# A change to a kernel

A Trainium2 kernel in raw Bass. Each change is traced through the code before it is run; then its result is given, and at the end why.

## The inputs

From the reference program:

~~~python
D_MODEL = 1024
BATCH = 1
SEQ = 1024
DEPTH = 1
DEC_BATCH = 8
DEC_SEQ = 1
PAST_LEN = 1024
PAGE_SIZE = 128
DA_HEADS = 4
DA_QK_DIM = 64
DA_V_DIM = 2 * DA_QK_DIM
FX_HEADS = 8
FX_DIM = 64
DA_Q_COLS = DA_HEADS * 2 * DA_QK_DIM
DA_K_COLS = DA_HEADS * 2 * DA_QK_DIM
DA_V_COLS = DA_HEADS * DA_V_DIM
FX_COLS = FX_HEADS * FX_DIM
D_IN = DA_Q_COLS + DA_K_COLS + DA_V_COLS + 3 * FX_COLS + FX_HEADS
MIX_WIDTH = DA_HEADS * DA_V_DIM + FX_HEADS * FX_DIM
D_FF = 2816
CONV_W = 3
ROPE_THETA = 10000.0
Q_BLOCK = 128
NORM_EPS = 1e-6
kernel_name = "hymba_diff_fox_convffn_step"
_drawn_inputs = setup_inputs
def setup_inputs(seed: int = 0) -> dict:
    key = jax.random.key(seed)
    ks = iter(jax.random.split(key, 40))
    f32 = jnp.float32
    nrm = lambda shape, s=1.0: jax.random.normal(next(ks), shape, f32) * s
    n_pages = PAST_LEN // PAGE_SIZE
    n_pool = (DEC_BATCH * n_pages * 5) // 4
    perm = jax.random.permutation(next(ks), n_pool)[:DEC_BATCH * n_pages]
    page_table = perm.reshape(DEC_BATCH, n_pages).astype(jnp.int32)
    return {
        "x_prompt": nrm((BATCH, SEQ, D_MODEL)),
        "x_sample": nrm((DEC_BATCH, DEC_SEQ, D_MODEL)),
        "cache_diff_k": nrm((DEPTH, n_pool, PAGE_SIZE, DA_HEADS, 2 * DA_QK_DIM)),
        "cache_diff_v": nrm((DEPTH, n_pool, PAGE_SIZE, DA_HEADS, DA_V_DIM)),
        "cache_fox_k": nrm((DEPTH, n_pool, PAGE_SIZE, FX_HEADS, FX_DIM)),
        "cache_fox_v": nrm((DEPTH, n_pool, PAGE_SIZE, FX_HEADS, FX_DIM)),
        "cache_fox_logf": jax.nn.log_sigmoid(3.0 + nrm((DEPTH, n_pool, PAGE_SIZE, FX_HEADS))),
        "state_ffn_conv": nrm((DEPTH, DEC_BATCH, CONV_W - 1, D_FF)),
        "page_table": page_table,
        "attn_pre_g": 1.0 + nrm((DEPTH, D_MODEL), 0.02),
        "w_in": nrm((DEPTH, D_MODEL, D_IN), D_MODEL ** -0.5),
        "b_f": 3.0 + nrm((DEPTH, FX_HEADS), 0.1),
        "lam_q1": nrm((DEPTH, DA_QK_DIM), 0.1),
        "lam_k1": nrm((DEPTH, DA_QK_DIM), 0.1),
        "lam_q2": nrm((DEPTH, DA_QK_DIM), 0.1),
        "lam_k2": nrm((DEPTH, DA_QK_DIM), 0.1),
        "subln_g": 1.0 + nrm((DEPTH, DA_V_DIM), 0.02),
        "w_o": nrm((DEPTH, MIX_WIDTH, D_MODEL), MIX_WIDTH ** -0.5),
        "attn_post_g": 1.0 + nrm((DEPTH, D_MODEL), 0.02),
        "ffn_pre_g": 1.0 + nrm((DEPTH, D_MODEL), 0.02),
        "w_gate": nrm((DEPTH, D_MODEL, D_FF), D_MODEL ** -0.5),
        "w_up": nrm((DEPTH, D_MODEL, D_FF), D_MODEL ** -0.5),
        "conv_w": nrm((DEPTH, CONV_W, D_FF), CONV_W ** -0.5),
        "conv_b": nrm((DEPTH, D_FF), 0.02),
        "w_down": nrm((DEPTH, D_FF, D_MODEL), D_FF ** -0.5),
        "ffn_post_g": 1.0 + nrm((DEPTH, D_MODEL), 0.02),
    }
def setup_inputs(seed=0):
    import zlib
    import numpy as np
    out = dict(_drawn_inputs(seed))
    spreads = {}
    factors = {'lam_q2': 8.0,
     'subln_g': 3.59,
     'attn_post_g': 3.51,
     'ffn_pre_g': 2.781,
     'conv_b': 5.025,
     'ffn_post_g': 16.997,
     'cache_fox_logf': 2.99}
    for name, (base, spread) in spreads.items():
        noise = np.random.default_rng([zlib.crc32(name.encode()), seed]).standard_normal(out[name].shape)
        drawn = base * np.exp(spread * noise) if base else spread * noise
        out[name] = __import__('jax').numpy.asarray(drawn.astype(out[name].dtype))
    for name, factor in factors.items():
        out[name] = (out[name] * factor).astype(out[name].dtype)
    return out
~~~

## The kernel

This version passes the check below. Parts that the changes do not touch are left out, as marked.

~~~python
import math
from contextlib import ExitStack
import numpy as np
import concourse.bass as bass
from concourse import mybir
F32 = mybir.dt.float32
F32R = mybir.dt.float32r
BF16 = mybir.dt.bfloat16
I32 = mybir.dt.int32
ALU = mybir.AluOpType
ACT = mybir.ActivationFunctionType
AX = mybir.AxisListType.X
P = 128
# ... lines 14 to 16 left out
NT = SEQ // P
# ... lines 18 to 27 left out
FC = FF // P
# ... lines 29 to 65 left out
    def at(self, off, name, cols, dt=F32):
        assert off + (2 if dt == BF16 else 4) * cols <= 212800, (name, off + 4 * cols)
        key = (off, name, cols, dt)
        if key not in self.made:
            self.made[key] = self._make(off, name, cols, dt)
        return self.made[key]
# ... lines 72 to 74 left out
def view(tensor, **dims):
    names = list(dims)
    return tensor[:, :].rearrange("p (%s) -> p %s" % (" ".join(names), " ".join(names)),
                             **{n: dims[n] for n in names[:-1]})
# ... lines 79 to 85 left out
R_FREE = R_OS + 4 * D
# ... lines 87 to 100 left out
def project(nc, io, place):
# ... lines 102 to 135 left out
    at = view(place.at(o, "a_t", 2 * SEQ), m=2, k=NT, q=P); o += 8 * SEQ
# ... lines 137 to 181 left out
    sem = lambda n: io["ctx"].enter_context(nc.semaphore("a_" + n))
# ... lines 183 to 298 left out
    with nc.Block() as block:
        @block.sync
        def _(sp):
# ... lines 302 to 384 left out
            for J in range(NJ):
# ... lines 386 to 409 left out
                elif 4 <= u < 7 and t == 0:
# ... lines 411 to 452 left out
        def _(pool):
            pool.memset(expo, -0.5).then_inc(zeroed, 1)
            pool.wait_ge(zeroed, 1)
            def split_lo(n):
                pool.wait_ge(w_hi_done, n + 1)
                pool.tensor_tensor(w_lo[:, n % 2, :, :], w_raw[:, n % 2, :, :], w_hi[:, n % 2, :, :].bitcast(F32), ALU.subtract).then_inc(w_lo_done, 1)
            for t in range(NS):
# ... lines 460 to 464 left out
                if t == 2:
                    split_lo(0)
# ... lines 467 to 469 left out
            for n in range(1, MAPS + 3):
                split_lo(n)
# ... lines 472 to 509 left out
            for J in range(NJ):
                u, t = unit(J), tile(J)
                n = {1: k_tile(u + 1) + 1, 5: k_tile(u + 2)}.get(t, len(TILES))
                if n < len(TILES):
                    split_lo(n)
# ... lines 515 to 547 left out
        def _(act):
# ... lines 549 to 565 left out
            def evac(c):
# ... lines 567 to 575 left out
                elif kind == "q":
                    act.activation(qo[:, u, third(i)], src, ACT.Copy, scale=SCALE).then_inc(z_evac, 1)
                elif kind == "k":
# ... lines 579 to 672 left out
            def chunks(part):
                for c, h in part:
# ... lines 675 to 715 left out
        def _(dve):
# ... lines 717 to 865 left out
            for J in range(NJ + 3):
# ... lines 867 to 878 left out
                if J < NJ:
                    for e in soft_at(J):
# ... lines 881 to 885 left out
                        elif e[0] == "mt":
                            row_maximum(e[1])
                        elif e[0] == "nm":
                            shift(e[1])
                        elif e[0] == "ls":
# ... lines 891 to 929 left out
        def _(pe):
# ... lines 931 to 940 left out
            def product(c, half, rows, w, wl, i):
                if half == 0 and c >= chunk_of(MAPS + 2, 0):
                    pe.wait_ge(z_evac, c)
                elif half == 0 and c >= 2:
# ... lines 945 to 1056 left out
            def soft(e):
# ... lines 1058 to 1067 left out
                elif e[0] == "mt":
                    pe.wait_ge(m1_done, e[1] + 1)
                    pe.transpose(bank(e)[0:2 * MAPS, 0:P], m1[:, :], ident[:, :]).then_inc(x_done, 1)
                elif e[0] == "nm":
                    pe.wait_ge(diag_done, e[1] + 1)
                    pe.matmul(bank(e)[:, 0:2 * MAPS], ones_sq[0:2 * MAPS, :], diag[0:2 * MAPS, :], start=True, stop=True).then_inc(x_done, 1)
                elif e[0] == "ls":
                    pe.wait_ge(l_done, DB)
                    dst = bank(e)
                    for b in range(DB):
                        ins = pe.matmul(dst[0:2 * MAPS, b:b + 1], l_parts[:, b, :], ones_sq[:, 0:1], start=True, stop=True)
                    ins.then_inc(x_done, 1)
                else:
                    wait_evacuated(pe, ("ls",))
                    dst = bank(e)
                    pe.transpose(dst[0:DB, 0:2 * MAPS], mx[0:2 * MAPS, :], ident[0:2 * MAPS, 0:2 * MAPS])
                    pe.transpose(dst[0:DB, 2 * MAPS:4 * MAPS], l_sum[0:2 * MAPS, :], ident[0:2 * MAPS, 0:2 * MAPS]).then_inc(x_done, 1)
            def value_page(g):
                b, n = divmod(g, PAGES)
                pe.wait_ge(v_in[g % 2], 32 * (g // 2 + 1))
                if n == 0:
                    pe.wait_ge(e_done, b + 1)
                    if b:
                        pe.wait_ge(od_evac, b)
                for k in range(2):
                    for half in range(2):
                        r, c = 64 * k + 32 * half, k * GRP + half * (GRP // 2)
                        ins = pe.matmul(PS[r:r + 4, 7, 0:GRP // 2], scores[:, b % 3, k, n, 4 * half:4 * half + 4], vpage[:, g % 2, c:c + GRP // 2],
                                        start=n == 0, stop=n == PAGES - 1, skip_group_check=True)
                ins.then_inc(v_used, 1)
            for J in range(NJ + 3):
                before, after = fill(J) if J < NJ else ([], [])
                if J < NJ:
                    scores_of(J)
                if J >= 3 and fox(J - 3):
                    wait_evacuated(pe, ("o", J - 3))
                    pe.transpose(bank(("b", J - 3))[:, 0:P], ot[:, (J - 3) % 2, :], ident[:, :]).then_inc(x_done, 1)
                if 2 <= J < NJ + 2 and fox(J - 2):
                    turn(J - 2, 1)
                for c, half in before:
                    chunk(c, (half,))
                if J < NJ:
                    for e in rows_at(J):
                        turn_rows(e)
                if 2 <= J < NJ + 2:
                    weighted_sum(J - 2)
                if J < NJ:
                    for e in soft_at(J):
                        soft(e)
                    for g in v_pages(J):
                        value_page(g)
                for c, half in after:
                    chunk(c, (half,))
                if 1 <= J <= NJ:
                    turn(J - 1, 0)
def decode(nc, io, place):
    return
# ... lines 1125 to 1131 stand in the diff
SET_BYTES = 8 * SLOTS * 4 * P
R_SETS = R_FREE
R_T = R_SETS + 2 * SET_BYTES
A11, A12, S1, A22, S2, S3, S4 = range(SLOTS)
def ffn_weights(io, place):
    lo_at = [3, 4, 5, 6, 0, 1, 2]
    hi, lo, raw = [], [], []
    for s in range(2):
        o = R_SETS + s * SET_BYTES
        hi.append(view(place.at(o, "wgu_hi", SLOTS * 4 * P, F32R), m=SLOTS, k=4, n=P))
        lo.append(view(place.at(o + SET_BYTES // 2, "wgu_lo", SLOTS * 4 * P, F32R), m=SLOTS, k=4, n=P))
        raw.append(view(place.at(o + SET_BYTES // 2, "wgu_raw", SLOTS * 4 * P), m=SLOTS, k=4, n=P))
    if "gu" not in io:
        io["gu"] = [io["ctx"].enter_context(io["nc"].semaphore("e_" + n)) for n in ("gu_in0", "gu_in1", "gu_hi", "gu_lo")]
    *gu_in, gu_hi, gu_lo = io["gu"]
    def part(slots, f, a, b):
        return slots[f % 2][:, lo_at[a]:lo_at[a] + b - a]
    def load(sp, f, up):
        w = io[("w_gate", "w_up")[up]].rearrange("(k p) n -> p k n", p=P)
        dst = part(raw, f, 2 * up, 2 * up + 2).rearrange("p m k n -> p (m k) n")
        sp.dma_start(dst, w[:, :, f * P:(f + 1) * P]).then_inc(gu_in[f % 2], 16)
    def loaded(eng, f):
        eng.wait_ge(gu_in[f % 2], 32 * (f // 2 + 1))
    def split_hi(act, f, a, b):
        act.activation(hi[f % 2][:, a:b], part(raw, f, a, b), ACT.Copy).then_inc(gu_hi, 1)
    def split_lo(pool, f, a, b):
        pool.tensor_tensor(part(lo, f, a, b), part(raw, f, a, b), hi[f % 2][:, a:b].bitcast(F32), ALU.subtract).then_inc(gu_lo, 1)
    return hi, (lambda f, m: lo[f % 2][:, lo_at[m]]), (lambda f, m: raw[f % 2][:, lo_at[m]]), gu_hi, gu_lo, load, loaded, split_hi, split_lo
def weight_parts(f, n):
    return (2 * f if f < PLAIN else 2 * PLAIN + 3 * (f - PLAIN)) + n + 1
def ffn_product(pe, PS, bank, w_hi, w_lo, ht_hi, ht_lo, f, up, i):
    for k in range(KC):
        m = 2 * up + k // 4
        high, low = w_hi[f % 2][:, m, k % 4, :], w_lo(f, m)[:, k % 4, :]
        for n, (w, a) in enumerate(((high, ht_hi), (high, ht_lo), (low, ht_hi))):
            ins = pe.matmul(PS[:, bank, 0:THIRD], w, a[:, k, i * THIRD:(i + 1) * THIRD],
                            start=(k == 0 and n == 0), stop=(k == KC - 1 and n == 2))
    return ins
def merge(nc, io, place):
    ident = place.at(R_ID, "ident", P)
    ht_hi = view(place.at(R_HI, "ht_hi", KC * TOK, F32R), k=KC, t=TOK)
    ht_lo = view(place.at(R_LO, "ht_lo", KC * TOK, F32R), k=KC, t=TOK)
    osamp = sample_output(place)
    w_raw, w_hi, w_lo = output_weights(place)
    o = R_FREE
    qo = attention_rows(place); o += 4 * MAPS * TOK
    o += 8 * KC * D
    xr = view(place.at(o, "x_residual", 2 * D), s=2, n=D); o += 8 * D
    g_sub = place.at(o, "g_sub", P); o += 4 * P
# ... lines 1181 to 1191 left out
    sem = lambda n: io["ctx"].enter_context(nc.semaphore("c_" + n))
# ... lines 1193 to 1211 left out
    w_ffn_hi, w_ffn_lo, _, gu_hi, gu_lo, load_ffn, loaded, split_ffn_hi, split_ffn_lo = ffn_weights(io, place)
    A, Y, X = 0, 16, 20
    io["row_loads"] = [n + 16 * len(range(s, NS, 2)) * (s < 2) for s, n in enumerate(row_loads)]
    with nc.Block() as block:
# ... lines 1216 to 1237 left out
        def _(pool):
# ... lines 1239 to 1253 left out
            for u in range(NS):
# ... lines 1255 to 1260 left out
                if NT - 2 <= u < NT:
                    up = u - (NT - 2)
                    pool.wait_ge(gu_hi, weight_parts(0, up))
                    split_ffn_lo(pool, 0, 2 * up, 2 * up + 2)
        @block.scalar
        def _(act):
# ... lines 1267 to 1291 left out
            for t in range(NS + 2):
# ... lines 1293 to 1305 left out
                if 0 <= u < NS:
# ... lines 1307 to 1313 left out
                    if NT - 2 <= u < NT:
                        up = u - (NT - 2)
                        loaded(act, 0)
                        split_ffn_hi(act, 0, 2 * up, 2 * up + 2)
        @block.vector
        def _(dve):
# ... lines 1320 to 1347 left out
            for t in range(NS + 2):
# ... lines 1349 to 1355 left out
                elif u >= 0:
# ... lines 1357 to 1374 left out
        def _(pe):
            b = 0
            def turn(t, part):
                nonlocal b
                n = rows(t)
                for half in range(2):
                    if b >= 4:
                        pe.wait_ge(t_lo, b - 3)
                    for k in range(4):
                        ins = pe.transpose(PS[:, 4 + b % 4, k * n:k * n + n], part(4 * half + k), ident[0:n, 0:n])
                    ins.then_inc(t_done, 1)
                    b += 1
            def turn_h(t):
                pe.wait_ge(h_done, t + 1)
                turn(t, lambda c: h[0:rows(t), c * P:(c + 1) * P])
            for t in range(-1, NS + 2):
                if t + 1 < NS:
                    pe.wait_ge(a_norm, 4 * (t + 2))
                    turn(t + 1, lambda c: attn(t + 1, c))
                if 0 <= t < NS:
                    pe.wait_ge(t_lo, a_batch[t] + 2)
                    if t >= 2:
                        pe.wait_ge(y_scaled, t - 1)
                    for half in range(2):
                        if half and t >= 2:
                            turn_h(t - 2)
                        for k in range(KC):
                            if t == 0 and half == 0:
                                pe.wait_ge(w_lo_done, k + 1)
                            for n, (a, w) in enumerate(((ht_hi, w_hi), (ht_hi, w_lo), (ht_lo, w_hi))):
                                ins = pe.matmul(PS[0:rows(t), 2 * (t % 2) + half, :], a[:, k, t * P:t * P + rows(t)],
                                                w[:, k, half * 512:half * 512 + 512],
                                                start=(n == 0 and k == 0), stop=(n == 2 and k == KC - 1))
                    ins.then_inc(b_done, 1)
                if t >= NS:
                    turn_h(t - 2)
                if t == NS:
                    pe.wait_ge(t_lo, h_batch[2 * THIRD // P] + 2)
                    pe.wait_ge(y_scaled, NS - 1)
                    pe.wait_ge(gu_lo, 1)
                    for i in range(2):
                        ffn_product(pe, PS, GATE_BANKS[i], w_ffn_hi, w_ffn_lo, ht_hi, ht_lo, 0, 0, i)
def ffn(nc, io, place):
    ident = place.at(R_ID, "ident", P)
    ht_hi = view(place.at(R_HI, "ht_hi", KC * TOK, F32R), k=KC, t=TOK)
    ht_lo = view(place.at(R_LO, "ht_lo", KC * TOK, F32R), k=KC, t=TOK)
    w_hi, w_lo, w_raw, gu_hi, gu_lo, load_weights, loaded, split_hi, split_lo = ffn_weights(io, place)
    NR = 2 * DB + 4
    NS = NT + 1
    cst = view(place.at(R_SMALL, "conv_consts", FC * NR), f=FC, r=NR)
    tails = view(place.at(R_SMALL + 1792, "gate_tails", FC * (DB + 2)), f=FC, r=DB + 2)
    stat = view(place.at(R_SMALL + 2688, "stat", 4 * 16), k=4, c=16)
    o = R_T
    t_hi = view(place.at(o, "t_hi", 3 * 4 * HALF, F32R), j=3, k=4, t=HALF)
    rows_in = place.at(o, "rows_in", FF); o += 4 * 3 * 4 * HALF
    t_lo = view(place.at(o, "t_lo", 3 * 4 * HALF, F32R), j=3, k=4, t=HALF)
    t_raw = view(place.at(o, "t_raw", 3 * 4 * HALF), j=3, k=4, t=HALF); o += 4 * 3 * 4 * HALF
    R_B = o
    GW = TOK + 8
    gb = view(place.at(o, "gate", 2 * GW), s=2, t=GW); o += 8 * GW
    cbuf = view(place.at(o, "conv", 2 * TOK), s=2, t=TOK); o += 8 * TOK
    ubuf = view(place.at(o, "up", 2 * TOK), s=2, t=TOK); o += 8 * TOK
    p1, u2, u3 = (view(place.at(o + (4 * HALF + 16) * n, name, HALF), s=2, t=PIECE) for n, name in enumerate(("p1", "u2", "u3"))); o += 12 * HALF + 48
    assert o <= 212800, o
    t1_raw = view(place.at(R_SETS + SET_BYTES + 4 * 4 * 4 * P, "t1_raw", 4 * HALF), k=4, t=HALF)
    state = cst[:, :, 0:2 * DB].rearrange("p f (b j) -> p f b j", j=2)
    taps = [cst[:, :, 2 * DB + j] for j in range(3)]
    bias = cst[:, :, 2 * DB + 3]
    NW = 5
    wd_at = lambda s: R_SETS + 8 * D * (s % NW) if s % NW < 2 else R_SETS + SET_BYTES + 8 * D * (s % NW - 2)
    a_at = lambda f: R_SETS + 16 * D + 8 * THIRD * f if f < 4 else R_T + 8 * THIRD * (f - 4)
    wd_hi = [place.at(wd_at(s), "wd_hi", D, F32R) for s in range(NW)]
    wd_lo = [place.at(wd_at(s) + 4 * D, "wd_lo", D, F32R) for s in range(NW)]
    wd_raw = [place.at(wd_at(s) + 4 * D, "wd_raw", D) for s in range(NW)]
    a_hi = [place.at(a_at(f), "act_hi", THIRD, F32R) for f in range(FC)]
    a_lo = [place.at(a_at(f) + 4 * THIRD, "act_lo", THIRD, F32R) for f in range(FC)]
    a_raw = [place.at(a_at(f) + 4 * THIRD, "act_raw", THIRD) for f in range(FC)]
    OS = 4
    acc = view(place.at(0, "acc", KC * TOK), d=KC, t=TOK)
    xr = view(place.at(4 * KC * TOK, "x2_rows", OS * D), s=OS, n=D)
    out = view(place.at(4 * KC * TOK + 4 * OS * D, "out_rows", OS * D), s=OS, n=D)
    sq = place.at(R_B, "y_squares", D)
    g_post = place.at(R_B + 4 * D, "ffn_post", D)
    tail_rows = place.at(R_B + 8 * D, "tail_rows", FF)
    a_dram = nc.dram_tensor("a_dram", (FC, P, TOK), F32).ap()
    PS = io["PS"]
    sem = lambda n: io["ctx"].enter_context(nc.semaphore("e_" + n))
    row_in, stored = io["row_in"], [sem(f"stored{s}") for s in range(OS)]
    a_stored = [sem("a_stored0"), sem("a_stored1")]
    down_in = [sem(f"down_in{s}") for s in range(NW)]
    rows_ready, cst_t, cst_done, zeroed = map(sem, ["rows_ready", "cst_t", "cst_done", "zeroed"])
    plain_done, plain_evac, prod_done, act_done, evac_done = map(
        sem, ["plain_done", "plain_evac", "prod_done", "act_done", "evac_done"])
    sum_step, t_step, t_hi_done = map(sem, ["sum_step", "t_step", "t_hi_done"])
    c_init, conv_done, gelu_done, mul_done, tail_done = map(
        sem, ["c_init", "conv_done", "gelu_done", "mul_done", "tail_done"])
    down_high, down_low, down_done, cell_act, cell_dve = map(sem, ["down_high", "down_low", "down_done", "cell_act", "cell_dve"])
    g_in, tt_done, tt_copy, conv_stored = map(sem, ["g_in", "tt_done", "tt_copy", "conv_stored"])
    t_done, y_sq, y_rstd, n_done, out_early, out_late = map(
        sem, ["t_done", "y_sq", "y_rstd", "n_done", "out_early", "out_late"])
    X, Y, Z = 2, 0, 4
    banks = lambda b: PS[:, b:b + 2, 0:PIECE]
    U2, U3, UP2, UP1, GATE2 = range(5)
    evacs = lambda f, n: 5 * (f - PLAIN) + n + 1
    prods = lambda f, n: 7 * (f - PLAIN) + n + 1
    first_half, second_half = slice(0, HALF), slice(HALF, TOK)
    halves = lambda row: row.rearrange("p (s t) -> p s t", s=2)
    def gate_ready(eng, f):
        if f < PLAIN:
            eng.wait_ge(plain_evac, 6 * f + 3)
        else:
            eng.wait_ge(act_done, 2 * (f - PLAIN) + 2)
            eng.wait_ge(evac_done, evacs(f, GATE2))
    def up_ready(eng, f):
        if f < PLAIN:
            eng.wait_ge(plain_evac, 6 * f + 6)
        else:
            eng.wait_ge(evac_done, evacs(f, UP1))
    def weights_free(eng, f, up):
        if f < 0:
            return
        if f < PLAIN:
            eng.wait_ge(plain_done, 2 * f + up + 1)
        else:
            eng.wait_ge(prod_done, prods(f, (2, 5)[up]))
# ... lines 1500 to 1534 left out
    with nc.Block() as block:
        @block.sync
        def _(sp):
            def load_wd(s):
                if s >= NW:
                    step_ready(sp, s - NW)
                elif s < 2:
# ... lines 1542 to 1566 left out
            sp.dma_start(rows_in[2 * DB:2 * DB + 3, :], io["conv_w"]).then_inc(rows_ready, 16)
            sp.dma_start(rows_in[2 * DB + 3:NR, :], io["conv_b"]).then_inc(rows_ready, 16)
            for up in range(2):
                load_weights(sp, 1, up)
            sp.dma_start(io["o_sconv"][:, 0, :], io["state_ffn_conv"][:, 1, :]).then_inc(conv_stored, 16)
            for f in range(FC):
                if f == FC - 1:
                    for s in range(4):
                        if s < 2:
                            load_wd(s)
                        load_a(s)
                if f:
                    store_a(f - 1)
                if f + 2 < FC:
                    for up in range(2):
                        weights_free(sp, f, up)
                        load_weights(sp, f + 2, up)
            for s in range(2, STEPS):
                if s == 9:
                    store_a(FC - 1)
                load_wd(s)
                if 4 <= s < 3 * FC:
                    load_a(s)
                if s == FC:
                    for n in range(2):
                        sp.wait_ge(a_stored[n], 16 * (FC // 2))
                    sp.wait_ge(tail_done, FC)
                    sp.dma_start(g_post[:, :], io["ffn_post_g"].to_broadcast([P, D])).then_inc(g_in, 16)
                if s == TAIL_STEP + NW + 6:
                    sp.wait_ge(tt_copy, 6)
                    sp.dma_start(io["o_conv"], tail_rows[0:2, :]).then_inc(conv_stored, 16)
                    sp.dma_start(io["o_sconv"][:, 1, :], tail_rows[2:2 + DB, :]).then_inc(conv_stored, 16)
                for t in range(NS):
                    if s == turn_step(t) - 2 and t < OS:
                        load_x2(t)
                    if t < EARLY and s == turn_step(t) + NW + 4:
                        store_y(t)
                        if t + OS < NS:
                            load_x2(t + OS)
            for t in range(EARLY, NS):
                store_y(t)
            sp.wait_ge(conv_stored, 48)
            for s in range(OS):
                sp.wait_ge(stored[s], 16 * ((NS + OS - 1 - s) // OS))
        @block.gpsimd
        def _(pool):
            pool.memset(stat[:, 3, :], -0.5).then_inc(zeroed, 1)
            for s in range(2):
                pool.memset(gb[:, s, 0:2], 0.0).then_inc(zeroed, 1)
            def tail(f):
# ... lines 1617 to 1638 stand in the diff
                pool.tensor_scalar(stat[0:n, 1, t:t + 1], stat[0:n, 0, t:t + 1], 1.0 / D, EPS, ALU.mult, ALU.add).then_inc(y_rstd, 1)
                pool.wait_ge(y_rstd, 2 * t + 1)
                pool.tensor_tensor(stat[0:n, 2, t:t + 1], stat[0:n, 1, t:t + 1], stat[0:n, 3, t:t + 1], ALU.pow).then_inc(y_rstd, 1)
                if t < EARLY:
                    u = t
                    pool.wait_ge(n_done, u + 1)
                    pool.wait_ge(row_in[u % OS], io["row_loads"][u % OS] + 16 * (u // OS + 1))
                    pool.tensor_tensor(out[:, u % OS, :], out[:, u % OS, :], xr[:, u % OS, :], ALU.add).then_inc(out_early, 1)
        @block.scalar
        def _(act):
            def start_conv(f):
                gate_ready(act, f)
                act.wait_ge(cst_done, 1)
                if f >= 2:
                    act.wait_ge(a_stored[f % 2], 16 * (f // 2))
                act.activation(cbuf[:, f % 2, :], gb[:, f % 2, 2:2 + TOK], ACT.Identity, bias=bias[:, f:f + 1], scale=taps[2][:, f:f + 1]).then_inc(c_init, 1)
            def gelu(f):
                act.wait_ge(conv_done, 4 * f + 4)
                act.activation(cbuf[:, f % 2, :], cbuf[:, f % 2, :], ACT.Gelu_apprx_tanh).then_inc(gelu_done, 1)
            def gate_buffer_free(f):
                if f >= 2:
                    act.wait_ge(conv_done, 4 * f - 4)
                    act.wait_ge(tail_done, f - 1)
            def high_weights(s):
                _, c = wd_columns(s)
                act.wait_ge(down_in[s % NW], down_loads(s))
                act.activation(wd_hi[s % NW][:, c], wd_raw[s % NW][:, c], ACT.Copy).then_inc(down_high, 1)
                if s < 3 * FC:
                    f = f_of(s)
                    act.activation(a_hi[f][:, :], a_raw[f][:, :], ACT.Copy).then_inc(down_high, 1)
            def evacuate(p):
                for d in d_of(p):
                    n = cell(p, d)
                    if n % 2 == 0:
                        cell_ready(act, p, d)
                        i = min(p, 2)
                        act.activation(acc[:, d, i * THIRD:(i + 1) * THIRD], PS[:, cell_bank(p, d), 0:THIRD], ACT.Copy).then_inc(cell_act, 1)
            def squares(t):
                n = rows(t)
                act.wait_ge(t_done, t + 1)
                if t:
                    act.wait_ge(y_sq, t)
                else:
                    act.wait_ge(conv_done, 4 * FC)
                    act.wait_ge(tail_done, FC)
                act.activation(sq[0:n, :], y_of(t), ACT.Square, accum_out=stat[0:n, 0, t:t + 1]).then_inc(y_sq, 1)
            act.wait_ge(zeroed, 3)
            for f in range(FC):
                n = f + 1
                if f == PLAIN:
                    act.wait_ge(plain_done, 2 * PLAIN)
                    act.wait_ge(t_step, 9)
                    act.activation(ht_hi[:, 0:4, second_half], t1_raw, ACT.Copy).then_inc(t_hi_done, 1)
                if f:
                    start_conv(f - 1)
                if f >= PLAIN:
                    if f > PLAIN:
                        act.wait_ge(evac_done, evacs(f - 1, UP1))
                    act.wait_ge(prod_done, prods(f, 0))
                    act.activation(p1, banks(X), ACT.Copy).then_inc(act_done, 1)
                if n < FC:
                    loaded(act, n)
                    split_hi(act, n, 0, 2)
                    if n < PLAIN:
                        split_hi(act, n, 2, 4)
                    else:
# ... lines 1705 to 1718 stand in the diff
                            act.activation(t_hi[:, j], t_raw[:, j], ACT.Copy).then_inc(t_hi_done, 1)
                    act.wait_ge(plain_done, 2 * f + 2)
                    if f >= 2:
                        act.wait_ge(mul_done, f - 1)
                    for i in range(3):
                        act.activation(ubuf[:, f % 2, i * THIRD:(i + 1) * THIRD], PS[:, UP_BANKS[i], 0:THIRD], ACT.Copy).then_inc(plain_evac, 1)
                else:
# ... lines 1726 to 1732 stand in the diff
                    gelu(FC - 1)
                if s > FC and f_of(s) == LAG - 1:
                    evacuate(sub(s) - 1)
                if s == TAIL_STEP + LAG:
                    for n in range(2):
                        act.wait_ge(a_stored[n], 16 * (FC // 2))
                for n in range(6):
                    if s == TAIL_STEP + n // 2 * 2 + LAG:
                        w = min(4, FC - 4 * n) * P
                        act.wait_ge(tt_done, n + 1)
                        act.activation(tail_rows[0:DB + 2, 4 * n * P:4 * n * P + w], PS[0:DB + 2, 4 + n % 2, 0:w], ACT.Copy).then_inc(tt_copy, 1)
                for t in range(EARLY):
                    if s == turn_step(t) + LAG:
                        squares(t)
            evacuate(3)
            for t in range(EARLY, NS):
                squares(t)
        @block.vector
        def _(dve):
            def sums(f):
                loaded(dve, f)
                if f - 2 >= PLAIN:
                    dve.wait_ge(prod_done, prods(f - 2, 6))
                if f == PLAIN + 1:
                    dve.wait_ge(t_step, 13)
                n = 4 * (f - PLAIN)
                a11, a12, a21, a22, s1, s2, s3, s4 = (w_raw(f, m) for m in (A11, A12, S1, A22, S1, S2, S3, S4))
                dve.tensor_tensor(s3, a11, a21, ALU.subtract).then_inc(sum_step, 1)
                dve.wait_ge(sum_step, n + 1)
                dve.tensor_tensor(s1, a21, a22, ALU.add).then_inc(sum_step, 1)
                dve.wait_ge(sum_step, n + 2)
# ... lines 1764 to 1769 stand in the diff
                dve.wait_ge(c_init, f + 1)
                if j == 0:
                    dve.wait_ge(conv_done, 4 * f + 2)
                dve.scalar_tensor_tensor(c[:, 0:SEQ], g[:, 2 - back:2 - back + SEQ], taps[j][:, f:f + 1], c[:, 0:SEQ],
                                         ALU.mult, ALU.add).then_inc(s, 1)
                dve.scalar_tensor_tensor(c[:, SEQ:], state[:, f, :, j], taps[j][:, f:f + 1], c[:, SEQ:],
                                         ALU.mult, ALU.add).then_inc(s, 1)
            def multiply(f):
                c = cbuf[:, f % 2, :]
                dve.wait_ge(gelu_done, f + 1)
                up_ready(dve, f)
                dve.tensor_tensor(c, c, ubuf[:, f % 2, :], ALU.mult).then_inc(mul_done, 1)
            def combine(f, n):
                dve.wait_ge(prod_done, prods(f, (1, 3, 4, 5, 6)[n]))
                if n == U2:
                    dve.wait_ge(act_done, 2 * (f - PLAIN) + 1)
                    if f > PLAIN:
                        dve.wait_ge(evac_done, evacs(f - 1, GATE2))
                elif n == UP2:
                    dve.wait_ge(evac_done, evacs(f, U3))
                    if f >= 2:
                        dve.wait_ge(mul_done, f - 1)
                elif n == GATE2:
                    dve.wait_ge(evac_done, evacs(f, U2))
                    dve.wait_ge(conv_done, 4 * f - 4)
                    dve.wait_ge(tail_done, f - 1)
                dst = (u2, u3, halves(ubuf[:, f % 2, second_half]), halves(ubuf[:, f % 2, first_half]),
                       halves(gb[:, f % 2, 2 + HALF:2 + TOK]))[n]
                dve.tensor_tensor(dst, banks((Y, Y, Z, Y, Z)[n]), (p1, p1, u3, p1, u2)[n], ALU.add).then_inc(evac_done, 1)
            b11, b12 = (slice(None), slice(0, 4), first_half), (slice(None), slice(0, 4), second_half)
            b21, b22 = (slice(None), slice(4, 8), first_half), (slice(None), slice(4, 8), second_half)
            high, low = (lambda b: ht_hi[b].bitcast(F32)), (lambda b: ht_lo[b].bitcast(F32))
            def token_sums(part):
                t2, t3, t4 = (t_raw[:, j] for j in range(3))
                if part == 0:
                    dve.tensor_tensor(t1_raw, high(b12), high(b11), ALU.subtract).then_inc(t_step, 1)
                    dve.tensor_tensor(t4, low(b12), low(b11), ALU.subtract).then_inc(t_step, 1)
                    dve.wait_ge(t_step, 2)
                    dve.tensor_tensor(t1_raw, t1_raw, t4, ALU.add).then_inc(t_step, 1)
                    dve.wait_ge(t_step, 3)
# ... lines 1810 to 1816 stand in the diff
                    dve.tensor_tensor(t3, t3, low(b11), ALU.subtract).then_inc(t_step, 1)
# ... lines 1818 to 1824 stand in the diff
                        dve.tensor_tensor(t_lo[:, j], t_raw[:, j], t_hi[:, j].bitcast(F32), ALU.subtract).then_inc(t_step, 1)
            def low_weights(s):
                _, c = wd_columns(s)
                dve.wait_ge(down_high, split_parts(s))
                dve.tensor_tensor(wd_lo[s % NW][:, c], wd_raw[s % NW][:, c], wd_hi[s % NW][:, c].bitcast(F32), ALU.subtract).then_inc(down_low, 1)
                if s < 3 * FC:
                    f = f_of(s)
                    dve.tensor_tensor(a_lo[f][:, :], a_raw[f][:, :], a_hi[f][:, :].bitcast(F32), ALU.subtract).then_inc(down_low, 1)
            def evacuate(p):
                for d in d_of(p):
                    n = cell(p, d)
                    if n % 2:
                        cell_ready(dve, p, d)
                        i = min(p, 2)
                        dve.tensor_copy(acc[:, d, i * THIRD:(i + 1) * THIRD], PS[:, cell_bank(p, d), 0:THIRD]).then_inc(cell_dve, 1)
            def norm(t):
                n = rows(t)
                if t == 0:
                    dve.wait_ge(g_in, 16)
                dve.wait_ge(y_rstd, 2 * t + 2)
                if t >= OS:
                    dve.wait_ge(stored[t % OS], 16 * (t // OS))
                dve.scalar_tensor_tensor(out[0:n, t % OS, :], y_of(t), stat[0:n, 2, t:t + 1], g_post[0:n, :], ALU.mult, ALU.mult).then_inc(n_done, 1)
                if t >= EARLY:
                    dve.wait_ge(n_done, t + 1)
                    dve.wait_ge(row_in[t % OS], io["row_loads"][t % OS] + 16 * (t // OS + 1))
                    dve.tensor_tensor(out[0:n, t % OS, :], out[0:n, t % OS, :], xr[0:n, t % OS, :], ALU.add).then_inc(out_late, 1)
            dve.wait_ge(cst_t, 1)
            dve.tensor_copy(cst[:, :, :], PS[:, 6, 0:FC * NR].rearrange("p (f r) -> p f r", r=NR)).then_inc(cst_done, 1)
            dve.wait_ge(cst_done, 1)
            for f in range(FC):
                n = f + 1
                if f > PLAIN:
                    combine(f - 1, GATE2)
                if f == PLAIN:
                    dve.wait_ge(t_hi_done, 4)
                    dve.tensor_tensor(ht_lo[b12], t1_raw, high(b12), ALU.subtract).then_inc(t_step, 1)
                if PLAIN <= n < FC:
                    sums(n)
                if f:
                    conv(f - 1, 1)
                if f >= PLAIN:
# ... lines 1867 to 1881 stand in the diff
                if s == 6:
                    multiply(FC - 1)
                if s > FC and f_of(s) == LAG - 1:
                    evacuate(sub(s) - 1)
                for t in range(EARLY):
                    if s == turn_step(t) + LAG + 2:
                        norm(t)
            evacuate(3)
            for t in range(EARLY, NS):
                norm(t)
        @block.tensor
        def _(pe):
            def plain(f, up):
                pe.wait_ge(gu_lo, weight_parts(f, up))
                for i in range(3):
                    if f:
                        pe.wait_ge(plain_evac, 6 * (f - 1) + 3 * up + i + 1)
                    if f == 0 and not up and i < 2:
                        continue
                    ins = ffn_product(pe, PS, (GATE_BANKS, UP_BANKS)[up][i], w_hi, w_lo, ht_hi, ht_lo, f, up, i)
                ins.then_inc(plain_done, 1)
            def product(f, n):
                bank, slot, first, source = (
                    (X, A11, True, (ht_hi[:, 0:4, first_half], ht_lo[:, 0:4, first_half])),
                    (Y, S2, True, (t_hi[:, 0], t_lo[:, 0])),
                    (X, A12, False, (ht_hi[:, 4:8, first_half], ht_lo[:, 4:8, first_half])),
                    (Y, S3, False, (t_hi[:, 1], t_lo[:, 1])),
                    (Z, S1, True, (ht_hi[:, 0:4, second_half], ht_lo[:, 0:4, second_half])),
                    (Y, A22, False, (t_hi[:, 2], t_lo[:, 2])),
                    (Z, S4, False, (ht_hi[:, 4:8, second_half], ht_lo[:, 4:8, second_half])))[n]
                a_high, a_low = source
                w_high, w_low = w_hi[f % 2][:, slot], w_lo(f, slot)
                for k in range(4):
                    for m, (w, a) in enumerate(((w_high, a_high), (w_high, a_low), (w_low, a_high))):
                        for piece in range(2):
                            ins = pe.matmul(PS[:, bank + piece, 0:PIECE], w[:, k, :], a[:, k, piece * PIECE:(piece + 1) * PIECE],
                                            start=first and k == 0 and m == 0, stop=k == 3 and m == 2, skip_group_check=True)
                ins.then_inc(prod_done, 1)
            def strassen(f):
                last = f - 1
                pe.wait_ge(gu_lo, weight_parts(f, 0))
                if f == PLAIN:
                    pe.wait_ge(plain_evac, 6 * PLAIN - 3)
                else:
                    pe.wait_ge(act_done, 2 * (f - PLAIN))
                product(f, 0)
                pe.wait_ge(gu_lo, weight_parts(f, 1))
                if f == PLAIN:
                    pe.wait_ge(plain_evac, 6 * PLAIN)
                    pe.wait_ge(t_step, 12)
                else:
                    pe.wait_ge(evac_done, evacs(last, UP1))
                product(f, 1)
                pe.wait_ge(act_done, 2 * (f - PLAIN) + 1)
# ... lines 1936 to 1938 left out
                pe.wait_ge(gu_lo, weight_parts(f, 2))
                if f == PLAIN:
# ... lines 1941 to 1944 left out
                pe.wait_ge(evac_done, evacs(f, U3))
                product(f, 5)
                pe.wait_ge(evac_done, evacs(f, UP2))
                product(f, 6)
            def down(s):
                p, f = sub(s), f_of(s)
                pe.wait_ge(down_low, split_parts(s))
                for d in d_of(p):
                    if f == 0 and p == 0 and d in (0, 4):
                        pe.wait_ge(evac_done, evacs(FC - 1, (UP1, GATE2)[d // 4]))
                        pe.wait_ge(act_done, 2 * (FC - PLAIN))
                    elif f == 0 and p:
# ... lines 1957 to 1963 left out
            def turn(t):
# ... lines 1965 to 1967 left out
                elif t == 1:
                    pe.wait_ge(tt_copy, 6)
                elif t < 7:
# ... lines 1971 to 1986 left out
            for f in range(PLAIN):
                for up in range(2):
                    plain(f, up)
                    if f == 0 and not up:
# ... lines 1991 to 1994 left out
            for f in range(PLAIN, FC):
# ... lines 1996 to 2029 left out
        place = Place(nc, 16544)
# ... lines 2031 to 2035 left out
        io.update(D_PADS=6, D_M1=12, D_DIAG=15, D_SUB=18, D_PN=20, D_L=24, D_GATED=28)
# ... lines 2037 to 2058 left out
~~~

## The check

Each version is built for the chip and then run in the instruction-level simulator with its race detector on. The run must end, and the outputs must be finite and agree with the reference within bounds. A version can fail by a data race, a semaphore race, a deadlock, NaN or inf, wrong values, a read of memory that it has not written, or a refusal by the build. The simulator fills memory that was never written with NaN and refuses most reads of bytes that still belong to an earlier tile.

## Change 1, to the kernel above

~~~diff
--- before.py
+++ after.py
@@ -1125,7 +1125,7 @@
 def attend(nc, io, place):
     return
 GATE_BANKS, UP_BANKS = (2, 3, 4), (0, 1, 5)
-PLAIN = 4
+PLAIN = 3
 HALF = TOK // 2
 PIECE = HALF // 2
 SLOTS = 7
@@ -1617,22 +1617,7 @@
                 gate_ready(pool, f)
                 pool.tensor_copy(tails[:, f, :], gb[:, f % 2, SEQ:SEQ + DB + 2]).then_inc(tail_done, 1)
             for f in range(FC):
-                n = f + 1
-                if f:
-                    tail(f - 1)
-                if n < PLAIN:
-                    for up in range(2):
-                        pool.wait_ge(gu_hi, weight_parts(n, up))
-                        split_lo(pool, n, 2 * up, 2 * up + 2)
-                elif n < FC:
-                    pool.wait_ge(sum_step, 4 * (n - PLAIN) + 4)
-                    pool.wait_ge(gu_hi, weight_parts(n, 0))
-                    split_lo(pool, n, A11, A12 + 1)
-                    pool.wait_ge(gu_hi, weight_parts(n, 1))
-                    split_lo(pool, n, S2, S4 + 1)
-                    pool.wait_ge(gu_hi, weight_parts(n, 2))
-                    split_lo(pool, n, S1, A22 + 1)
-            tail(FC - 1)
+                tail(f)
             for t in range(NS):
                 n = rows(t)
                 pool.wait_ge(y_sq, t + 1)
@@ -1705,14 +1690,18 @@
                         act.wait_ge(sum_step, 4 * (n - PLAIN) + 4)
                         split_hi(act, n, S2, S4 + 1)
                         split_hi(act, n, S1, A22 + 1)
+                else:
+                    high_weights(0)
                 if f:
                     gelu(f - 1)
+                if f == FC - 1:
+                    high_weights(1)
                 gate_buffer_free(f)
                 if f < PLAIN:
                     act.wait_ge(plain_done, 2 * f + 1)
                     for i in range(3):
                         act.activation(gb[:, f % 2, 2 + i * THIRD:2 + (i + 1) * THIRD], PS[:, GATE_BANKS[i], 0:THIRD], ACT.Copy).then_inc(plain_evac, 1)
-                    if f == 2:
+                    if f == PLAIN - 1:
                         act.wait_ge(cst_done, 1)
                         act.wait_ge(t_step, 9)
                         for j in range(3):
@@ -1726,7 +1715,8 @@
                     act.wait_ge(prod_done, prods(f, 2))
                     act.activation(halves(gb[:, f % 2, 2:2 + HALF]), banks(X), ACT.Copy).then_inc(act_done, 1)
             for s in range(STEPS):
-                high_weights(s)
+                if s >= 2:
+                    high_weights(s)
                 if s == 4:
                     start_conv(FC - 1)
                 if s == 6:
@@ -1764,6 +1754,12 @@
                 dve.tensor_tensor(s2, s1, a11, ALU.subtract).then_inc(sum_step, 1)
                 dve.wait_ge(sum_step, n + 3)
                 dve.tensor_tensor(s4, a12, s2, ALU.subtract).then_inc(sum_step, 1)
+            def low_parts(f, n):
+                dve.wait_ge(gu_hi, weight_parts(f, n))
+                if f < PLAIN:
+                    split_lo(dve, f, 2 * n, 2 * n + 2)
+                else:
+                    split_lo(dve, f, *((A11, A12 + 1), (S2, S4 + 1), (S1, A22 + 1))[n])
             def conv(f, j):
                 c, g = cbuf[:, f % 2, :], gb[:, f % 2, :]
                 back, s = 2 - j, conv_done
@@ -1810,7 +1806,7 @@
                     dve.tensor_tensor(t2, high(b22), t1_raw, ALU.subtract).then_inc(t_step, 1)
                     dve.wait_ge(t_step, 4)
                     dve.tensor_tensor(t2, t2, low(b22), ALU.add).then_inc(t_step, 1)
-                elif part == 1:
+                if part == 1:
                     dve.wait_ge(t_step, 5)
                     dve.tensor_tensor(t3, t2, high(b11), ALU.subtract).then_inc(t_step, 1)
                     dve.wait_ge(t_step, 6)
@@ -1818,7 +1814,7 @@
                     dve.tensor_tensor(t4, high(b21), t2, ALU.subtract).then_inc(t_step, 1)
                     dve.wait_ge(t_step, 8)
                     dve.tensor_tensor(t4, t4, low(b21), ALU.add).then_inc(t_step, 1)
-                elif part == 2:
+                if part == PLAIN - 1:
                     dve.wait_ge(t_step, 9)
                     for j in range(3):
                         dve.wait_ge(t_hi_done, j + 1)
@@ -1867,15 +1863,29 @@
                     combine(f, U2)
                 if f:
                     conv(f - 1, 0)
+                if n < FC:
+                    low_parts(n, 0)
+                elif f == FC - 1:
+                    low_weights(0)
+                if f:
                     multiply(f - 1)
+                if n < FC:
+                    low_parts(n, 1)
                 if f >= PLAIN:
-                    for e in (U3, UP2, UP1):
-                        combine(f, e)
+                    combine(f, U3)
+                if PLAIN <= n < FC:
+                    low_parts(n, 2)
+                elif f == FC - 1:
+                    low_weights(1)
+                if f >= PLAIN:
+                    combine(f, UP2)
+                    combine(f, UP1)
                 else:
                     token_sums(f)
             combine(FC - 1, GATE2)
             for s in range(STEPS):
-                low_weights(s)
+                if s >= 2:
+                    low_weights(s)
                 if s == 4:
                     conv(FC - 1, 1)
                     conv(FC - 1, 0)
~~~

### Trace

1. The hunks in diff order.
 - `PLAIN = 3` (was 4): moves `weight_parts`, `evacs`, `prods`, the buffer parity of the first Strassen block and the act/dve/pe branches.
 - Pool: both `split_lo` branches go; `tail(f)` runs for all f. Semaphores `gu_lo`, `sum_step`, `gu_hi`.
 - Act: `high_weights(0)`, `high_weights(1)` enter f = 21; `if f == 2` becomes `if f == PLAIN - 1`; the step loop skips s < 2.
 - Dve: `low_parts(f, n)` is new and writes `lo[f % 2]`.
 - `token_sums`: `elif part == 1` becomes `if`; `elif part == 2` becomes `if part == PLAIN - 1`.
 - Dve main loop: `low_parts(n, 0..2)`, `low_weights(0)`, `low_weights(1)` interleaved with `conv`, `multiply`, `combine`; the step loop skips s < 2.

2. Sizes. D = 1024, SEQ = 1024 and DB = 8 give TOK = 1032, HALF = 516, PIECE = 258, FC = 22. SET_BYTES = 8*7*4*128 = 28672, half 14336. One slot is 4*128*4 = 2048 bytes. In a set, the `hi` slots are at 0..14336 and `lo`/`raw` at 14336..28672, in the order `lo_at = [3, 4, 5, 6, 0, 1, 2]`: A11, A12, S1, A22 at positions 3 to 6, and S2, S3, S4 at 0, 1, 2.

3. `weight_parts` with PLAIN = 3: f = 0 gives 1, 2; f = 1 gives 3, 4; f = 2 gives 5, 6; f = 3 gives 7, 8, 9; f = 4 gives 10, 11, 12. Act adds two `gu_hi` per plain f and three per Strassen f, in the order slots 0:2, S2:S4, S1:A22. `low_parts(3, 1)` waits `gu_hi` 8 and writes S2..S4; `low_parts(3, 2)` waits 9 and writes S1, A22. The merge adds the first two of each. The counts agree, and pe waits 7, 8, 9 for the matching products.

4. Does moving `gu_lo` to dve deadlock early? Dve f = 0 runs `low_parts(1, 0)`, waiting `gu_hi` 3, which act gives at f = 0 before it waits `plain_done` 1. Pe `plain(1, 0)` waits `gu_lo` 3, then supplied. Dve f = 1: conv(0), `low_parts(2, 0)` waits 5 (act f = 1, `split_hi(act, 2, 0, 2)`), and `multiply(0)` waits `gelu_done` 1, which act issues after the splits and after `conv_done` 4. Dve f = 2: `sums(3)` first gives `sum_step` 4; act f = 2 waits that 4, then splits, then runs `gelu(1)`; dve's `multiply(1)` follows. No cycle up to here.

5. Token sums. Parts run at f = 0, 1, 2. Part 0 gives `t_step` 1..5, part 1 gives 6..9, part 2 waits `t_hi_done` 1..3 and gives 10..12. Act at f = 2 waits `t_step` 9 and writes `t_hi`. The steps fit PLAIN = 3, since `token_sums` runs for f < 3.

6. Who still needs `t1_raw`? It is written in part 0 (`t_step` 1 and 3) and read at f == PLAIN = 3: act's `act.activation(ht_hi[:, 0:4, second_half], t1_raw, ACT.Copy)` and dve's `dve.tensor_tensor(ht_lo[b12], t1_raw, high(b12), ALU.subtract)`. Its address is `R_SETS + SET_BYTES + 4 * 4 * 4 * P`: set 1 at offset 8192. Length is 4*516*4 = 8256, so it ends at 16448. It therefore covers `hi[1]` slots S2, S3, S4 (8192..14336), all of `raw[1]`/`lo[1]` position 0 (S2, 14336..16384) and 64 bytes of position 1 (S3).

7. Which block first uses those bytes? Plain blocks use slots 0 to 3 only: `hi` 0..8192 and `raw` positions 3..6, clear of it. With PLAIN = 4 the first Strassen block is f = 4, set 0, and f = 5, set 1, is guarded by `if f == PLAIN + 1: dve.wait_ge(t_step, 13)`. With PLAIN = 3 the first Strassen block is f = 3, and 3 % 2 = 1: set 1. The guard now fires for f = 4, which is set 0.

8. Is block 3 kept off `t1_raw` by something else? At dve f = 2, `if PLAIN <= n < FC: sums(n)` calls `sums(3)`. It waits `loaded(dve, 3)`; `f - 2 >= PLAIN` is false, and so is `f == PLAIN + 1`. It writes s3 at position 1 and s2 at position 0 of `raw[1]`, so the last 2112 bytes of `t1_raw` are lost. At act f = 2, after `sum_step` 4, `split_hi(act, n, S2, S4 + 1)` writes `hi[1][:, 4:7]`, the first 6144 bytes. Both stand earlier in program order than the f = 3 reads of `t1_raw`. Only part 0 used it before that, and its reads are done by `t_step` 5. The whole of T1 is replaced by weight sums, high parts or low parts, so products 4 onward would have the wrong source.

9. Are the overwrites ordered with the reads? Dve f = 2 also runs `low_parts(3, 1)`, after `multiply(1)`: `split_lo(dve, 3, S2, S4 + 1)` writes `lo[1]` positions 0..2, again the tail of `t1_raw`. Act's read at f = 3 follows `plain_done` 6 and `t_step` 9. `plain_done` 6 needs `gu_lo` 6, from dve's `low_parts(2, 1)` at f = 1, and `plain_evac` 12 from act f = 1. `t_step` 9 is dve f = 1. Other act waits at f = 2 include `sum_step` 4, `conv_done` 8 (through gelu(1)), `tail_done` 1, `mul_done` 1, and `cst_done` 1. All precede `low_parts(3, 1)`, whose increment is `gu_lo` 8. Nothing act has waited on covers it, so dve's write and act's read of the same SBUF bytes are unordered.

10. The same place holds a second unordered pair. Act's `split_hi(act, 3, S2, S4 + 1)` write is announced by `gu_hi` 8, yet act reads those bytes as `t1_raw` with no wait on `gu_hi` and none on anything derived from it. Other act instructions lie between, which on the chip may leave the data landed. The Trainium skill's VectorE page says a same-engine read after write needs a semaphore or an intervening op, and names a ScalarE case. The dve/act pair of step 9 does not depend on this.

11. Could dve's own f = 3 read be safe? It waits `t_hi_done` 4, after act's copy, and only then reads `t1_raw`; contents are already replaced. This is a wrong value on top of the race.

12. Remaining places. Pool `tail(f)` keeps `gate_ready`, and `tail_done` still counts to 22. `high_weights(0)` at act f = 21 writes into set 0 at `wd_at(0)` (offset 0..8192 of set 0), which block 20 last used; its readiness rests on `down_in`, guarded by `load_wd`, whose lines are left out. `low_weights(0)` waits `split_parts(0)`, also left out. Neither comes before f = 3. Block 21 uses set 1, and s = 0, 1 stay in set 0.

13. Weighing. The parity change puts the first Strassen block on the set that hosts `t1_raw`. The overwrite in program order is certain. The race detector meets the unordered pair of step 9 (dve `low_parts(3, 1)` against act's `t1_raw` copy), which is unordered on every schedule. No build limit or hang is found before it. The forecast is a data race.

Verdict before the run: it fails with a data race (chance of passing: 3 in 100).

### Result

The version failed with a data race.

~~~text
RaceCondition: Single-core race (core 0)
READ(t1_raw_101_11851) without proper synchronization with prior op WRITE(wgu_lo_86_10494) which is DVE instruction #856, but this READ is only synchronized with DVE instructions through #853.
Prior Instruction I-13374 : DVE TensorTensor wait:S[e_gu_hi]>=8 out=[dt.float32r@wgu_lo_86_10494_set:[[3584, 128], [1, 1536]]] in=[dt.float32@wgu_raw_87_10495_set:[[3584, 128], [1, 1536]], dt.float32@wgu_hi_85_10493_set+2048:[[3584, 128], [1, 1536]]] op=AluOpType.subtract  update:S[e_gu_lo]++1
Current Instruction I-12645 : ACT Activation wait:S[e_t_step]>=9 out=[dt.float32r@ht_hi_13_62_set+516:[[8256, 128], [1032, 4], [1, 516]]] in=[dt.float32@t1_raw_101_11851_set:[[2064, 128], [1, 2064]], 0, 1, 0] func=ActivationFunctionType.Copy  update:S[e_t_hi_done]++1
~~~

## Trying a fix

Step 9 found it: the DVE write waiting `e_gu_hi` >= 8 is `low_parts(3, 1)` into `wgu_lo`, DVE instruction #856, and the read of `t1_raw` waiting `e_t_step` >= 9 is synchronized only through #853. Setting `PLAIN = 3` put block 3 on the set hosting `t1_raw`.

~~~diff
--- before.py
+++ after.py
@@ -1437,5 +1437,5 @@
     p1, u2, u3 = (view(place.at(o + (4 * HALF + 16) * n, name, HALF), s=2, t=PIECE) for n, name in enumerate(("p1", "u2", "u3"))); o += 12 * HALF + 48
     assert o <= 212800, o
-    t1_raw = view(place.at(R_SETS + SET_BYTES + 4 * 4 * 4 * P, "t1_raw", 4 * HALF), k=4, t=HALF)
+    t1_raw = view(place.at(R_SETS + (PLAIN + 1) % 2 * SET_BYTES + 4 * 4 * 4 * P, "t1_raw", 4 * HALF), k=4, t=HALF)
     state = cst[:, :, 0:2 * DB].rearrange("p f (b j) -> p f b j", j=2)
     taps = [cst[:, :, 2 * DB + j] for j in range(3)]
~~~

T1 moves to set 0, bytes 8192 to 16448. Blocks 0 and 2 use only slots below 8192 and from 20480 there. Block 4 is its first Strassen user, and `sums(4)` waits `t_step` 13, which follows both late reads. No count or total size changes. The remaining risk is an order fault around `high_weights(0)` or a left-out wait tied to `PLAIN`, or accuracy with one more Strassen block; these weigh less than the closed fault. Chance of passing: 85 in 100.

The patched version passed the check.

The pass confirms that moving `t1_raw` removes the race and that no second fault follows in the simulator; it was not run on a chip. It cures the fault: T1's bytes are reused only after its late reads. It gives up no part of the change. No other printed place needs mending. The cause's "put block 3 on the set hosting `t1_raw`" is false: `f % 2` put it there before too; `PLAIN = 3` made it Strassen.

## Why change 1 failed

The code gives the rule: one region, two owners, and a wait keyed to block `PLAIN + 1`, so with that wait as it stands T1 must lie in that block's set. Before the change block 5 was that block, and `sums(5)` waited `t_step` 13 before the splits of S2 to S4. A chip would be harmed (not run): `sums(3)` and `split_hi(act, n, S2, S4 + 1)` overwrite T1 before its read in program order, so wrong values follow even without the race.

The trace in hindsight. Step 9 decided it. The byte sums of step 6 and the counts of steps 3 and 5 hold.

Step 8 is false in "products 4 onward would have the wrong source". Only index 4 reads the rows that `t1_raw` fills, `ht_hi[:, 0:4, second_half]` and its `ht_lo` pair. Index 6 reads rows `4:8` of `second_half`, which `t1_raw` never enters, and index 5 reads `t_hi[:, 2]` and `t_lo[:, 2]`, which come from other buffers.

The overwrites in steps 8 and 11, and the same-engine pair in step 10, are not in the message, and no run tested them alone. The patched address removes all of them. Step 12 gives the write of `high_weights(0)` too loosely: `wd_hi[0]` is only 0..4096 of set 0 (4096..8192 is `wd_raw`/`wd_lo`), and it also writes `a_hi[0]` at offset 16384 if `f_of(0)`, whose lines are left out, is 0. Step 12 rested on left-out lines for `load_wd` and `split_parts`; the patched version's pass gives it no fault in the simulator.

To carry over. When a constant shifts which block comes first in a double-buffered set, recompute the parity of every scratch buffer laid over one of the sets, and check that the wait keyed to that constant still guards the set the scratch lies in.
